# A change to a kernel

A Trainium2 kernel in raw Bass. Each change is traced through the code before it is run; then its result is given, and at the end why.

## The inputs

From the reference program:

~~~python
D_MODEL = 1024
BATCH = 1
SEQ = 512
DEPTH = 1
D_MIX = D_MODEL
HEAD_SIZE = 64
RWKV_DIM = D_MIX // 2
RWKV_HEADS = RWKV_DIM // HEAD_SIZE
POOL_DIM = D_MIX - RWKV_DIM
POOL_WINDOWS = (2, 4, 8, 16)
POOL_GROUPS = len(POOL_WINDOWS)
POOL_GROUP_DIM = POOL_DIM // POOL_GROUPS
DECAY_LORA = max(32, int(round(1.8 * D_MODEL ** 0.5 / 32)) * 32)
AAA_LORA = max(32, int(round(1.8 * D_MODEL ** 0.5 / 32)) * 32)
GATE_LORA = max(32, int(round(0.6 * D_MODEL ** 0.8 / 32)) * 32)
N_DIR = 2
RWKV_IN = 3 * RWKV_DIM + N_DIR * DECAY_LORA + N_DIR * AAA_LORA + GATE_LORA
D_IN = RWKV_IN + POOL_DIM
RWKV_SPLITS = (RWKV_DIM, 2 * RWKV_DIM, 3 * RWKV_DIM,
               3 * RWKV_DIM + N_DIR * DECAY_LORA,
               3 * RWKV_DIM + N_DIR * DECAY_LORA + N_DIR * AAA_LORA)
GN_EPS = 64e-5
RMS_EPS = 1e-5
N_KEYS = 128
N_EXPERTS = N_KEYS * N_KEYS
PEER_HEADS = 8
PEER_TOPK = 16
PEER_QDIM = 256
PEER_KHALF = PEER_QDIM // 2
PEER_BLOCK = 128
CHUNK = 64
N_PREV_CHUNKS = 8
def setup_inputs(seed=0):
    out = dict(first_inputs(seed))
    for name, value in second_inputs(seed + 1).items():
        if name != "x":
            out[name + "_2"] = value
    return out
def setup_inputs(seed=0):
    import zlib
    import numpy as np
    out = dict(_drawn_inputs(seed))
    spreads = {}
    factors = {'k_k': 3.299,
     'ln_x_w': 3.224,
     'ln_x_b': 3.119,
     'n1_g_2': 5.155,
     'n2_g_2': 5.327,
     'rel_bias_2': 4.732,
     'n3_g_2': 7.283,
     'nf_g_2': 2.781}
    for name, (base, spread) in spreads.items():
        noise = np.random.default_rng([zlib.crc32(name.encode()), seed]).standard_normal(out[name].shape)
        drawn = base * np.exp(spread * noise) if base else spread * noise
        out[name] = __import__('jax').numpy.asarray(drawn.astype(out[name].dtype))
    for name, factor in factors.items():
        out[name] = (out[name] * factor).astype(out[name].dtype)
    return out
~~~

## The kernel

This version passes the check below. Parts that the changes do not touch are left out, as marked.

~~~python
import numpy as np
from contextlib import ExitStack
import concourse.bass as bass
from concourse import mybir
F32 = mybir.dt.float32
F32R = mybir.dt.float32r
U32 = mybir.dt.uint32
ALU = mybir.AluOpType
ACT = mybir.ActivationFunctionType
AX = mybir.AxisListType
P = 128
T = 512
TT = T // P
D = 1024
KD = D // P
HEAD = 64
PAIRS = 4
# ... lines 18 to 22 left out
RMS_EPS1 = 1e-5
RMS_EPS2 = 1e-6
N_KEYS = 128
TOPK = 16
PH = 8
SLOTS = PH * TOPK
D_FF = 2816
KF = D_FF // P
# ... lines 31 to 33 left out
DS = bass.ds
B_R, B_K, B_V, B_WD, B_AD, B_GD, B_POOL, N_IN1 = 0, 4, 8, 12, 13, 14, 16, 20
N_SHIFT = 16
GATE_REST = 32
C_QA, C_KA, C_VA, C_QB, C_KB, C_VB, C_QI, C_KI, C_WI, C_GA, C_GB, N_IN2 = 0, 4, 8, 12, 16, 17, 18, 22, 23, 24, 32, 40
# ... lines 39 to 56 left out
class Signals:
    def __init__(self, nc, ctx):
        self.nc, self.used = nc, []
        ctx.callback(self.close)
# ... lines 61 to 66 left out
class Own:
    def __init__(self, eng, sem, base=0):
        self.eng, self.sem, self.base, self.n = eng, sem, base, 0
    def add(self, ins):
        ins.then_inc(self.sem, 1)
        self.n += 1
    def wait(self, back=0):
        self.eng.wait_ge(self.sem, self.base + (self.n - back))
# ... lines 75 to 77 left out
def hold(eng, sem, value, pace):
    eng.wait_ge(sem, value)
    eng.sem_inc(pace, 1)
def bcast(ap, axis, n):
# ... lines 82 to 105 stand in the diff
        w_hi = ctx.enter_context(nc.sbuf_tensor(f"{tag}_w_hi", [P, SLOT, kt, P], F32R))
        w_lo = ctx.enter_context(nc.sbuf_tensor(f"{tag}_w_lo", [P, SLOT, kt, P], F32R))
        out = ctx.enter_context(nc.psum_tensor(f"{tag}_out", [P, RING, T], F32))
        w_in = [signal(f"{tag}_weights{b}") for b in range(SLOT)]
        rounded = signal(f"{tag}_rounded")
        parted = signal(f"{tag}_parted")
        ev = evacuation
# ... lines 113 to 135 stand in the diff
                    sp.dma_start(raw[:, b % SLOT], source(i * RING + (b + SLOT))).then_inc(w_in[b % SLOT], 16)
# ... lines 137 to 186 stand in the diff
    def scalar(self, nc, act, i, b):
        pass
    def vector(self, nc, dve, i, b):
        xb = at_block(self.x, i * RING + b)
# ... lines 191 to 213 stand in the diff
    def scalar(self, nc, act, i, b):
        if b % 2 == 0:
            n = i * (RING // 2) + b // 2
            for first in (C_GA, C_GB):
                g = at_block(self.pr, n + first)
                ins = nc.scalar.activation(g, g, ACT.Sigmoid)
            ins.then_inc(self.half, 1)
    def vector(self, nc, dve, i, b):
        if b % 2:
            n = i * (RING // 2) + b // 2
            dve.wait_ge(self.half, n + 1)
            ga, gb = at_block(self.pr, n + C_GA), at_block(self.pr, n + C_GB)
            nc.vector.tensor_tensor(ga, self.out[:, b - 1], ga, ALU.mult)
# ... lines 227 to 243 stand in the diff
                nc.scalar.activation(sq[:, k], x[:, k], ACT.Square).then_inc(squared, 1)
# ... lines 245 to 254 stand in the diff
                if k % 2:
                    pe.wait_ge(own, 1 + (k + 1) // 2)
                else:
# ... lines 258 to 269 stand in the diff
            for k in range(1, KD, 2):
                nc.vector.tensor_tensor(sq[:, k], x[:, k], x[:, k], ALU.mult).then_inc(own, 1)
            dve.wait_ge(rooted, 1)
# ... lines 273 to 284 stand in the diff
        rest = ctx.enter_context(nc.sbuf_tensor("shift_rest", [P, N_SHIFT], F32))
        q = ctx.enter_context(nc.sbuf_tensor("shift_sum", [P, 4, T], F32))
        factors, kept, added, put, own, pace = (
            signal(f"shift_{n}") for n in ("factors", "kept", "added", "put", "own", "pace"))
        rounds = N_SHIFT // 4
        block = ctx.enter_context(nc.Block())
# ... lines 291 to 293 left out
        def _(dve):
# ... lines 295 to 298 left out
            nc.vector.tensor_scalar(rest[:, :], rest[:, :], -1.0, 1.0, ALU.mult, ALU.add).then_inc(factors, 1)
            with dve.Fori(0, rounds) as i:
                for b in range(4):
                    n = 4 * i + b
                    dve.wait_ge(kept, n + 1)
                    nc.vector.scalar_tensor_tensor(out=q[:, b], in0=cols(n, 0), scalar=mu0[:, DS(n, 1)], in1=q[:, b],
                                                   op0=ALU.mult, op1=ALU.add).then_inc(own, 1)
                for b in range(4):
                    n = 4 * i + b
                    dve.wait_ge(own, n + 4)
                    nc.vector.scalar_tensor_tensor(out=q[:, b], in0=cols(n, 2), scalar=mu1[:, DS(n, 1)], in1=q[:, b],
                                                   op0=ALU.mult, op1=ALU.add).then_inc(added, 1)
# ... lines 311 to 322 left out
def rwkv_operands(nc, q, lora, vec, consts, ar, bk, kk, kd_sum, w_end):
    with ExitStack() as ctx:
        signal = Signals(nc, ctx)
        omk = ctx.enter_context(nc.sbuf_tensor("omk", [P, PAIRS], F32))
        nrm = ctx.enter_context(nc.sbuf_tensor("nrm", [P, T], F32))
        sq = ctx.enter_context(nc.sbuf_tensor("kk_sq", [P, PAIRS, T], F32))
# ... lines 329 to 348 left out
        own = signal("operands_own")
        reset = consts("reset")
        block = ctx.enter_context(nc.Block())
# ... lines 352 to 443 left out
        signal = Signals(nc, ctx)
        def sb(name, *shape):
            return ctx.enter_context(nc.sbuf_tensor(name, [P, 2, PAIRS, *shape], F32))
# ... lines 447 to 460 left out
        own = signal("rec_own")
# ... lines 462 to 471 left out
        for e, name, last in (("a", "WideU", "N2T"), ("v", "WideA", "Y")):
# ... lines 473 to 479 left out
            def _(dve):
                for w in (Vw, Bw, Kw, Aw, Uw, MTw):
                    nc.vector.memset(w[:, :, :, :], 0.0)
            @block.gpsimd
            def _(pool):
                for w in (a_w, b_w, k_w, v_w, Sw, S):
                    nc.gpsimd.memset(w[:, :, :, :], 0.0)
        block = ctx.enter_context(nc.Block())
# ... lines 488 to 711 left out
        signal = Signals(nc, ctx)
# ... lines 713 to 724 left out
        scaled = signal("pool_scaled")
        stored = signal("pool_stored")
        own = signal("pool_own")
        block = ctx.enter_context(nc.Block())
        @block.sync
        def _(sp):
            sp.dma_start(w_sb[:, :, :], pool_w.rearrange("p (g n) -> p g n", g=4)).then_inc(got, 16)
            sp.dma_start(ic[:, :, :], inv_counts.rearrange("p (g n) -> p g n", g=4)).then_inc(got, 16)
            sp.wait_ge(scaled, 4)
            sp.dma_start(y_dram, mixed[:, :, :].rearrange("p g t -> p (g t)")).then_inc(stored, 16)
            sp.wait_ge(stored, 16)
        @block.scalar
        def _(act):
            act.wait_ge(own, 1)
            nc.scalar.copy(wide[:, :, pad:pad + T], p[:, B_POOL:B_POOL + 4, 1:T + 1]).then_inc(padded, 1)
            for g in range(4):
                act.wait_ge(mixed_s, g + 1)
                nc.scalar.activation(mixed[:, g], out[:, g], ACT.Copy, scale=scale[:, g:g + 1]).then_inc(scaled, 1)
# ... lines 743 to 759 left out
        def _(pe):
            pe.wait_ge(got, 32)
            for g in range(4):
                pe.wait_ge(pooled_s, g + 1)
                nc.tensor.matmul(out[:, g], w_sb[:, g], pooled[:, g], start=True, stop=True).then_inc(mixed_s, 1)
def gate_and_bonus(nc, q, kd_sum, g_up, r_k, consts, v, gate_dram, bonus_dram):
    with ExitStack() as ctx:
        signal = Signals(nc, ctx)
# ... lines 768 to 779 left out
        own = signal("gb_own")
        block = ctx.enter_context(nc.Block())
        @block.sync
        def _(sp):
            sp.dma_start(up[:, :, :], g_up.rearrange("p (a n) -> p a n", a=2)).then_inc(got, 16)
            sp.wait_ge(made, PAIRS)
            sp.dma_start(gate_dram, gate[:, :, :].rearrange("p a t -> p (a t)")).then_inc(stored, 16)
            sp.wait_ge(bonuses, PAIRS)
            sp.dma_start(bonus_dram, rk[:, :, :].rearrange("p a t -> p (a t)")).then_inc(stored, 16)
            sp.wait_ge(stored, 32)
        @block.scalar
        def _(act):
            nc.scalar.activation(q[:, B_GD:B_GD + 2], q[:, B_GD:B_GD + 2], ACT.Sigmoid).then_inc(sig, 1)
            nc.scalar.copy(v[:, :, :], q[:, B_V:B_V + PAIRS])
            for p in range(PAIRS):
                act.wait_ge(gates, p + 1)
                nc.scalar.copy(gate[:, p], out[:, 0, p]).then_inc(made, 1)
# ... lines 797 to 809 left out
        def _(dve):
            for p in range(PAIRS):
                nc.vector.scalar_tensor_tensor(out=rk[:, p], in0=q[:, B_R + p], scalar=r_k[:, p:p + 1], in1=kd_sum[:, p],
                                               op0=ALU.mult, op1=ALU.mult).then_inc(rks, 1)
            for p in range(PAIRS):
                dve.wait_ge(sums, p + 1)
                nc.vector.tensor_tensor(rk[:, p], out[:, 1, p], q[:, B_V + p], ALU.mult).then_inc(bonuses, 1)
def head_norm(nc, o, lnw, lnb, consts, saved, y):
    with ExitStack() as ctx:
        signal = Signals(nc, ctx)
        c = ctx.enter_context(nc.sbuf_tensor("centred", [P, PAIRS, T], F32))
        sq = ctx.enter_context(nc.sbuf_tensor("centred_sq", [P, PAIRS, T], F32))
        gate = ctx.enter_context(nc.sbuf_tensor("gate_again", [P, PAIRS, T], F32))
        bonus = ctx.enter_context(nc.sbuf_tensor("bonus_again", [P, PAIRS, T], F32))
        epst = ctx.enter_context(nc.sbuf_tensor("gn_eps", [P, 1], F32))
        out = ctx.enter_context(nc.psum_tensor("gn_out", [P, 2, PAIRS, T], F32))
        got = signal("saved_in")
        added = signal("directions_added")
# ... lines 828 to 831 left out
        own = signal("gn_own")
        block = ctx.enter_context(nc.Block())
        @block.sync
        def _(sp):
            for dst, src in ((gate[:, :, :], saved[0]), (bonus[:, :, :], saved[1]), (y[:, PAIRS:2 * PAIRS], saved[2])):
                sp.dma_start(dst, src.rearrange("p (a t) -> p a t", a=PAIRS)).then_inc(got, 16)
            sp.wait_ge(got, 48)
        @block.tensor
        def _(pe):
            for p in range(PAIRS):
                pe.wait_ge(added, p + 1)
                nc.tensor.matmul(out[:, 0, p], consts("heads"), o[:, 0, p], start=True, stop=True).then_inc(means, 1)
            for p in range(PAIRS):
                pe.wait_ge(squares, p + 1)
                nc.tensor.matmul(out[:, 1, p], consts("heads"), sq[:, p], start=True, stop=True).then_inc(variances, 1)
        @block.scalar
        def _(act):
            act.wait_ge(own, 1)
            for p in range(PAIRS):
                act.wait_ge(variances, p + 1)
                nc.scalar.activation(sq[:, p], out[:, 1, p], ACT.Sqrt, bias=epst[:, 0:1], scale=1.0 / HEAD).then_inc(roots, 1)
# ... lines 853 to 872 left out
def turn(nc, tag, pairs, ident, width=P):
    groups = len(pairs)
    with ExitStack() as ctx:
        signal = Signals(nc, ctx)
# ... lines 877 to 879 left out
        block = ctx.enter_context(nc.Block())
        @block.tensor
        def _(pe):
            for g, (srcs, _) in enumerate(pairs):
                if g >= 4:
                    pe.wait_ge(taken[g % 2], (g - 4) // 2 + 1)
                for j, s in enumerate(srcs):
                    mm = nc.tensor.transpose(out[:, g % 4, j, :], s, ident)
                mm.then_inc(turned, 1)
# ... lines 889 to 905 left out
        signal = Signals(nc, ctx)
        def sb(name, *shape, dt=F32):
            return ctx.enter_context(nc.sbuf_tensor(name, [P, *shape], dt))
# ... lines 909 to 918 left out
        part = sb("cand_part", 2, PH, TOPK, dt=U32)
# ... lines 920 to 936 left out
        total = ctx.enter_context(nc.psum_tensor("expert_total", [P, 2, T], F32))
        keys_in, scored, copied, routed, shifted, exped, own, pace = map(signal, (
            "keys_in", "scores_ready", "scores_copied", "tile_routed", "gate_shifted", "gate_exped", "route_own", "pace"))
# ... lines 940 to 944 left out
        rounds = SLOTS // ROUND
        per_segment = rounds // SEGMENTS
        groups = SLOTS // SLOTS_IN_GROUP
        block = ctx.enter_context(nc.Block())
        @block.sync
        def _(sp):
            sp.dma_start(kT[:, :, :], keys.rearrange("p (a n) -> p a n", n=P)).then_inc(keys_in, 16)
# ... lines 952 to 1051 left out
                def step(ins):
                    ins.then_inc(own, 1)
                    n[0] += 1
                    hold(dve, own, t * per + n[0], pace)
# ... lines 1056 to 1149 left out
        signal = Signals(nc, ctx)
        out = ctx.enter_context(nc.psum_tensor(f"{tag}_back", [P, 4, T], F32))
        turned = signal(f"{tag}_back_turned")
        added = signal(f"{tag}_back_added")
        block = ctx.enter_context(nc.Block())
        @block.tensor
        def _(pe):
            for k in range(KD):
                if k >= 4:
                    pe.wait_ge(added, k - 3)
                for t in range(TT):
                    mm = nc.tensor.transpose(out[:, k % 4, t * P:(t + 1) * P], tok[:, t, k * P:(k + 1) * P], ident)
                mm.then_inc(turned, 1)
        @block.vector
        def _(dve):
            for k in range(KD):
                dve.wait_ge(turned, k + 1)
                nc.vector.tensor_tensor(x[:, k], out[:, k % 4], x[:, k], ALU.add).then_inc(added, 1)
def rope(nc, pr, swap, tables):
    with ExitStack() as ctx:
        signal = Signals(nc, ctx)
# ... lines 1171 to 1175 left out
        free = signal("rope_free")
        own = signal("rope_own")
        rounds = 5
        first = (C_QB, C_QI)
        block = ctx.enter_context(nc.Block())
# ... lines 1181 to 1183 left out
        def _(sp):
            sp.dma_start(tab[:, :, :], tables.rearrange("p (a t) -> p a t", a=2)).then_inc(got, 16)
        @block.tensor
        def _(pe):
            with pe.Fori(0, rounds) as i:
                for b in range(2):
                    pe.wait_ge(free, 2 * i + b + 1)
                    nc.tensor.matmul(out[:, b], swap, blk(b, i), start=True, stop=True).then_inc(swapped, 1)
# ... lines 1192 to 1206 left out
        signal = Signals(nc, ctx)
# ... lines 1208 to 1214 left out
        added = signal("index_added")
        own = signal("index_own")
        pace = signal("index_pace")
        units = [(t, h) for h in range(8) for t in range(1, TT)]
        block = ctx.enter_context(nc.Block())
        @block.tensor
        def _(pe):
            for n, (t, h) in enumerate(units):
                if n >= 4:
                    pe.wait_ge(relus, n - 3)
                rows = slice(HEAD * (h % 2), HEAD * (h % 2) + HEAD)
                keys = P * (t + 1)
                nc.tensor.matmul(out[:, n % 4, 0:keys], pr[rows, C_QI + h // 2, t * P:(t + 1) * P], pr[rows, C_KI, 0:keys],
                                 start=True, stop=True).then_inc(dots, 1)
        @block.scalar
        def _(act):
            for n, (t, h) in enumerate(units):
                act.wait_ge(dots, n + 1)
                if n >= 4:
                    act.wait_ge(added, n - 3)
                keys = P * (t + 1)
                nc.scalar.activation(relu[:, n % 4, 0:keys], out[:, n % 4, 0:keys], ACT.Relu, scale=HEAD ** -0.5).then_inc(relus, 1)
# ... lines 1237 to 1274 left out
def attention(nc, tag, q_of, k_of, v_of, bias_of, ident, o):
    SB, PB = 4, 4
    with ExitStack() as ctx:
        signal = Signals(nc, ctx)
        qs = ctx.enter_context(nc.sbuf_tensor(f"{tag}_q", [P, T], F32))
        ks = ctx.enter_context(nc.sbuf_tensor(f"{tag}_k", [P, T], F32))
        vs = ctx.enter_context(nc.sbuf_tensor(f"{tag}_v", [P, TT, P], F32))
        prob = ctx.enter_context(nc.sbuf_tensor(f"{tag}_p", [P, SB, T], F32))
        pT = ctx.enter_context(nc.sbuf_tensor(f"{tag}_pT", [P, 2, T], F32))
        mx = ctx.enter_context(nc.sbuf_tensor(f"{tag}_mx", [P, SB], F32))
        nm = ctx.enter_context(nc.sbuf_tensor(f"{tag}_nm", [P, SB], F32))
        sm = ctx.enter_context(nc.sbuf_tensor(f"{tag}_sm", [P, SB], F32))
        rc = ctx.enter_context(nc.sbuf_tensor(f"{tag}_rc", [P, SB], F32))
        s_ps = ctx.enter_context(nc.psum_tensor(f"{tag}_s_ps", [P, PB, T], F32))
        t_ps = ctx.enter_context(nc.psum_tensor(f"{tag}_t_ps", [P, 2, T], F32))
        o_ps = ctx.enter_context(nc.psum_tensor(f"{tag}_o_ps", [P, T], F32))
        def sem(name):
            return signal(f"{tag}_{name}")
        qk_in, v_in, scored, biased, shifted, exped, normed = map(
            sem, ("qk_in", "v_in", "scored", "biased", "shifted", "exped", "normed"))
        turned, taken, summed, stored, own, pace = map(sem, ("turned", "taken", "summed", "stored", "own", "pace"))
        units = [(hh, t) for hh in range(2) for t in range(TT)]
        NU = len(units)
        block = ctx.enter_context(nc.Block())
# ... lines 1299 to 1312 left out
        def _(pe):
            pe.sem_inc(turned, SB)
            pe.sem_inc(summed, 2)
            with pe.Fori(0, PAIRS) as i:
                pe.wait_ge(qk_in, i + 1)
                for step in range(NU + 3):
# ... lines 1319 to 1327 left out
                    if 2 <= step < NU + 2:
# ... lines 1329 to 1332 left out
                        for j in range(t + 1):
                            mm = nc.tensor.transpose(t_ps[:, u % 2, j * P:(j + 1) * P], prob[:, u % SB, j * P:(j + 1) * P], ident)
                        mm.then_inc(turned, 1)
                    if 3 <= step:
# ... lines 1337 to 1343 left out
                        for j in range(t + 1):
                            mm = nc.tensor.matmul(o_ps[rows, t * P:(t + 1) * P], vs[:, j, rows], pT[:, u % 2, j * P:(j + 1) * P],
# ... lines 1346 to 1348 left out
        def _(act):
            act.sem_inc(taken, 2)
            act.sem_inc(stored, 1)
            with act.Fori(0, PAIRS) as i:
                for step in range(NU + 2):
                    if step < NU:
# ... lines 1355 to 1358 left out
                        nc.scalar.activation(prob[:, u % SB, 0:keys], prob[:, u % SB, 0:keys], ACT.Exp,
                                             bias=nm[:, u % SB:u % SB + 1], accum_out=sm[:, u % SB:u % SB + 1]).then_inc(exped, 1)
# ... lines 1361 to 1370 left out
        def _(dve):
            dve.sem_inc(biased, PB)
            per = 2 * NU
            with dve.Fori(0, PAIRS) as i:
                n = 0
                for step in range(NU + 1):
# ... lines 1377 to 1391 left out
                    if 1 <= step:
# ... lines 1393 to 1397 left out
                        nc.vector.reciprocal(rc[:, c], sm[:, c]).then_inc(own, 1)
                        n += 1
                        dve.wait_ge(own, per * i + n)
                        nc.vector.tensor_scalar(prob[:, u % SB, 0:keys], prob[:, u % SB, 0:keys], rc[:, c], None,
                                                ALU.mult).then_inc(normed, 1)
                assert n == per
def load(nc, tag, *copies):
    with ExitStack() as ctx:
        signal = Signals(nc, ctx)
        got = signal(f"{tag}_loaded")
        block = ctx.enter_context(nc.Block())
        @block.sync
        def _(sp):
            for dst, src in copies:
                sp.dma_start(dst, src).then_inc(got, 16)
            sp.wait_ge(got, 16 * len(copies))
def parts(nc, ctx, tag, blocks):
    return [ctx.enter_context(nc.sbuf_tensor(f"{tag}_{n}", [P, blocks, T], F32R)) for n in ("hi", "lo")]
def swiglu_ffn(nc, tag, x, weight, consts, w_in, w_out):
    with ExitStack() as ctx:
# ... lines 1418 to 1428 stand in the diff
            for j, b in enumerate(blocks)]
def build(nc, io):
    out = io["out"]
# ... lines 1432 to 1435 left out
    with ExitStack() as whole:
        const_sb = whole.enter_context(nc.sbuf_tensor("const_sb", [P, N_CONST], F32))
        vec_sb = whole.enter_context(nc.sbuf_tensor("vec_sb", [P, N_VEC], F32))
        def consts(name):
            at, n = C_AT[name]
            return const_sb[:, at:at + n]
        def vec(name):
            at, n = V_AT[name]
            return vec_sb[:, at:at + n]
        x = whole.enter_context(nc.sbuf_tensor("x", [P, KD, T], F32))
        load(nc, "start", (const_sb[:, :], io["consts"]), (vec_sb[:, :], io["vec"]), (x[:, :, :], x_in))
        with ExitStack() as s1:
            ar = s1.enter_context(nc.sbuf_tensor("ar", [P, 2, 2, PAIRS, T], F32))
            bk = s1.enter_context(nc.sbuf_tensor("bk", [P, 2, 2, PAIRS, T], F32))
            v = s1.enter_context(nc.sbuf_tensor("v_kept", [P, PAIRS, T], F32))
            w_end = s1.enter_context(nc.sbuf_tensor("w_end", [P, 2, NCHUNK, PAIRS], F32))
# ... lines 1452 to 1460 stand in the diff
                with nc.sbuf_tensor("kd_sum", [P, PAIRS, T], F32) as kd_sum:
                    with nc.sbuf_tensor("kk", [P, PAIRS, T], F32) as kk, nc.sbuf_tensor("lora", [P, 2, PAIRS * P], F32) as lora:
                        load(nc, "lora", (lora[:, :, :], io["lora"].rearrange("p (a n) -> p a n", a=2)))
                        rwkv_operands(nc, q, lora, vec, consts, ar, bk, kk, kd_sum, w_end)
                    gate_and_bonus(nc, q, kd_sum, io["g_up"], vec("r_k"), consts, v, gate_dram, bonus_dram)
            o = ar[:, :, 0]
            recurrence(nc, ar, bk, v, w_end, consts, o)
# ... lines 1468 to 1487 stand in the diff
                return s3.enter_context(nc.sbuf_tensor(name, shape, dt))
            pr = sb("pr", [P, N_IN2, T])
            va, vb, wi = sb("va_tok", [P, TT, PAIRS * P]), sb("vb_tok", [P, TT, P]), sb("wi_tok", [P, TT, 8])
# ... lines 1491 to 1498 stand in the diff
            blk = lambda b: pr[:, b, :].rearrange("p a t -> p (a t)")
            with nc.sbuf_tensor("toeplitz", [P, 8, T], F32) as toe:
                line = io["bias_line"]
                L = line.shape[1]
# ... lines 1503 to 1505 left out
                load(nc, "bias", (toe[:, :, :], bass.AP(lines.tensor, P - 1, [[L - 1, P], [P * L, 8], [1, T]])))
                with nc.Block() as block:
                    @block.vector
                    def _(dve):
                        nc.vector.memset(toe[0:HEAD, :, T - HEAD:T], NEG)
# ... lines 1511 to 1514 left out
            with nc.sbuf_tensor("mask_b", [P, TT, T], F32) as m:
                index_mask(nc, pr, wi, m)
                attention(nc, "attb", lambda i: blk(DS(i + C_QB, 1)), lambda i: pr[:, C_KB, :],
                          lambda i: vb[:, :, :], lambda i, hh, t: m[:, t, 0:P * (t + 1)], consts("ident"), ob)
# ... lines 1519 to 1533 stand in the diff
    head, tok = n // HEAD, n % HEAD
    same = head[:, None] == head[None, :]
    near = (tok[:, None] // SUB) == (tok[None, :] // SUB)
    low = same & (tok[:, None] > tok[None, :])
# ... lines 1538 to 1546 left out
    parts = {
# ... lines 1548 to 1555 left out
    consts = np.concatenate([np.asarray(parts[k], np.float32) for k, _ in CONSTS], axis=1)
# ... lines 1557 to 1565 left out
        for half, sign in ((0, -1), (1, 1)):
# ... lines 1567 to 1577 left out
def _layout(inp):
    a = {k: np.asarray(v) for k, v in inp.items()}
    one = {k: v[0] for k, v in a.items() if v.ndim > 1}
    consts, inv_counts, rope = _shape_constants()
    rw = 12 * P + 2 * P + P + GATE_REST
    w_in = one["w_in"]
    w_in1 = np.concatenate([_widen(w_in[:, :rw], N_SHIFT * P), w_in[:, rw:]], axis=1)
    mu = _widen(one["shift_mu"], N_SHIFT * P)
    vectors = dict(norm1=one["norm1_w"], mu0=mu[0], mu1=mu[1], w0=one["w0"], a0=one["a0"], k_k=one["k_k"], k_a=one["k_a"],
                   r_k=one["r_k"], lnw=one["ln_x_w"], lnb=one["ln_x_b"], pool_scale=one["pool_scale"], norm2=one["norm2_w"],
                   norm_f=a["norm_f_w"], n1=one["n1_g_2"], n2=one["n2_g_2"], n3=one["n3_g_2"], nf=a["nf_g_2"])
    io = {
# ... lines 1590 to 1622 left out
    io = {k: nc.dram_tensor(f"in_{k}", v.shape, mybir.dt.from_np(v.dtype), kind="ExternalInput").ap() for k, v in arrays.items()}
# ... lines 1624 to 1628 left out
~~~

## The check

Each version is built for the chip and then run in the instruction-level simulator with its race detector on. The run must end, and the outputs must be finite and agree with the reference within bounds. A version can fail by a data race, a semaphore race, a deadlock, NaN or inf, wrong values, a read of memory that it has not written, or a refusal by the build. The simulator fills memory that was never written with NaN and refuses most reads of bytes that still belong to an earlier tile.

## Change 1, to the kernel above

~~~diff
--- before.py
+++ after.py
@@ -82,24 +82,18 @@
     dims = [list(x) for x in ap.ap]
     dims.insert(axis, [0, n])
     return bass.AP(ap.tensor, ap.offset, dims)
-def split(nc, tag, src, hi, lo):
-    with ExitStack() as ctx:
-        signal = Signals(nc, ctx)
-        rounded = signal(f"{tag}_rounded")
-        block = ctx.enter_context(nc.Block())
-        n = src.shape[1]
-        @block.scalar
-        def _(act):
-            for k in range(n):
-                nc.scalar.copy(hi[:, k], src[:, k]).then_inc(rounded, 1)
-        @block.vector
-        def _(dve):
-            for k in range(n):
-                dve.wait_ge(rounded, k + 1)
-                nc.vector.tensor_tensor(lo[:, k], src[:, k], hi[:, k].bitcast(F32), ALU.subtract)
 RING = 4
 SLOT = 2
-def gemm(nc, tag, w, kt, rhs, nblocks, evacuation):
+class Operand:
+    def __init__(self, hi, lo, src=None, weight=None):
+        self.hi, self.lo, self.src, self.weight = hi, lo, src, weight
+class Norm:
+    def __init__(self, nc, ctx, tag, x, weight, ones, eps, normed=None, sq=None):
+        def sb(name, *dims):
+            return ctx.enter_context(nc.sbuf_tensor(f"{tag}_{name}", [P, *dims], F32))
+        self.x, self.weight, self.ones, self.eps, self.normed = x, weight, ones, eps, normed
+        self.sq, self.rstd, self.epst = sb("sq", KD, T) if sq is None else sq, sb("rstd", T), sb("eps", 1)
+def gemm(nc, tag, w, kt, operands, nblocks, evacuation, norm=None):
     with ExitStack() as ctx:
         signal = Signals(nc, ctx)
         raw = ctx.enter_context(nc.sbuf_tensor(f"{tag}_w", [P, SLOT, kt, P], F32))
@@ -113,23 +107,47 @@
         ev.out, ev.done, ev.free, ev.own, ev.half = out, signal(f"{tag}_products"), signal(f"{tag}_banks_free"), signal(
             f"{tag}_own"), signal(f"{tag}_half")
         done = ev.done
+        size = 2 if kt <= 8 else 6
+        pieces = [slice(k, min(k + size, kt)) for k in range(0, kt, size)]
+        last = len(pieces) - 1
+        piece_in = [signal(f"{tag}_piece{q}") for q in range(last)] + [w_in[0]]
+        piece_rounded, piece_parted, x_rounded, x_parted = (
+            signal(f"{tag}_{n}") for n in ("piece_rounded", "piece_parted", "x_rounded", "x_parted"))
+        if norm:
+            total = ctx.enter_context(nc.psum_tensor(f"{tag}_total", [P, T], F32))
+            squared, squared_p, added, summed, rooted, scaled = (
+                signal(f"{tag}_{n}") for n in ("squared", "squared_p", "added", "summed", "rooted", "scaled"))
         rounds = nblocks // RING
-        assert rounds * RING == nblocks and rounds > 1
+        assert rounds * RING == nblocks and rounds > 1 and SLOT == 2
         block = ctx.enter_context(nc.Block())
         def source(n):
             return w[DS(n * P, P), :].rearrange("p (k n) -> p k n", n=P)
-        def turns(eng, start, step):
-            for b in range(SLOT):
-                start(b)
-            with eng.Fori(0, rounds - 1) as i:
+        def turns(eng, start, step, first_turn=None):
+            start()
+            if first_turn:
+                first_turn()
+            with eng.Fori(1 if first_turn else 0, rounds - 1) as i:
                 for b in range(RING):
                     step(i, b, True)
             for b in range(RING):
                 step(rounds - 1, b, b + SLOT < RING)
+        def part(high):
+            for q, piece in enumerate(pieces):
+                if operands[0].src is not None:
+                    for k in range(piece.start, piece.stop):
+                        high(operands[0], k, k)
+                high(None, q, None)
+            for o, operand in enumerate(operands[1:]):
+                if operand.src is not None:
+                    for k in range(kt):
+                        high(operand, k, (o + 1) * kt + k)
+            high(None, None, None)
         @block.sync
         def _(sp):
-            def first(b):
-                sp.dma_start(raw[:, b], source(b)).then_inc(w_in[b], 16)
+            def first():
+                for q, piece in enumerate(pieces):
+                    sp.dma_start(raw[:, 0, piece], source(0)[:, piece]).then_inc(piece_in[q], 16)
+                sp.dma_start(raw[:, 1], source(1)).then_inc(w_in[1], 16)
             def step(i, b, more):
                 if more:
                     sp.wait_ge(parted, RING * i + b + 1)
@@ -137,50 +155,150 @@
             turns(sp, first, step)
         @block.tensor
         def _(pe):
-            with pe.Fori(0, rounds) as i:
-                for b in range(RING):
+            def products(i, b, first_turn=False):
+                if first_turn and b == 0:
+                    pe.wait_ge(ev.free, 1)
+                else:
                     pe.wait_ge(parted, RING * i + b + 1)
                     pe.wait_ge(ev.free, RING * i + b + 1)
-                    hi, lo = rhs(b)
-                    s = b % SLOT
-                    for k in range(kt):
-                        nc.tensor.matmul(out[:, b], w_hi[:, s, k], hi[:, k], start=(k == 0), stop=False)
-                        nc.tensor.matmul(out[:, b], w_hi[:, s, k], lo[:, k], start=False, stop=False)
-                        mm = nc.tensor.matmul(out[:, b], w_lo[:, s, k], hi[:, k], start=False, stop=(k == kt - 1))
-                    mm.then_inc(done, 1)
+                operand = operands[b % len(operands)]
+                hi, lo = operand.hi, operand.lo
+                s = b % SLOT
+                for k in range(kt):
+                    if first_turn and b == 0 and k % size == 0:
+                        q = k // size
+                        if q < last:
+                            pe.wait_ge(piece_parted, q + 1)
+                        else:
+                            pe.wait_ge(parted, 1)
+                    if first_turn and b < len(operands) and operand.src is not None:
+                        pe.wait_ge(x_parted, b * kt + k + 1)
+                    nc.tensor.matmul(out[:, b], w_hi[:, s, k], hi[:, k], start=(k == 0), stop=False)
+                    nc.tensor.matmul(out[:, b], w_hi[:, s, k], lo[:, k], start=False, stop=False)
+                    mm = nc.tensor.matmul(out[:, b], w_lo[:, s, k], hi[:, k], start=False, stop=(k == kt - 1))
+                mm.then_inc(done, 1)
+            for b in range(RING):
+                products(0, b, True)
+                if norm and b == 1:
+                    pe.wait_ge(added, KD - 1)
+                    nc.tensor.matmul(total[:, :], norm.ones, norm.sq[:, 0], start=True, stop=True).then_inc(summed, 1)
+            with pe.Fori(1, rounds) as i:
+                for b in range(RING):
+                    products(i, b)
+        @block.gpsimd
+        def _(pool):
+            if norm:
+                for k in range(0, KD, 2):
+                    nc.gpsimd.tensor_tensor(norm.sq[:, k], norm.x[:, k], norm.x[:, k], ALU.mult).then_inc(squared_p, 1)
         @block.scalar
         def _(act):
             def high(n, turn):
                 act.wait_ge(w_in[n % SLOT], 16 * turn)
                 nc.scalar.copy(w_hi[:, n % SLOT], raw[:, n % SLOT]).then_inc(rounded, 1)
+            def first_high(operand, k, _):
+                if operand is None and k is None:
+                    high(1, 1)
+                elif operand is None:
+                    act.wait_ge(piece_in[k], 16)
+                    nc.scalar.copy(w_hi[:, 0, pieces[k]], raw[:, 0, pieces[k]]).then_inc(
+                        piece_rounded if k < last else rounded, 1)
+                elif operand.weight is None:
+                    nc.scalar.copy(operand.hi[:, k], operand.src[:, k]).then_inc(x_rounded, 1)
+                else:
+                    nc.scalar.activation(operand.hi[:, k], operand.src[:, k], ACT.Copy,
+                                         scale=operand.weight[:, k:k + 1]).then_inc(x_rounded, 1)
+            def start():
+                act.sem_inc(ev.free, RING)
+                part(first_high)
+                if norm:
+                    for k in range(1, KD, 2):
+                        nc.scalar.activation(norm.sq[:, k], norm.x[:, k], ACT.Square).then_inc(squared, 1)
             def step(i, b, more):
                 act.wait_ge(done, RING * i + b + 1)
                 ev.scalar(nc, act, i, b)
                 if more:
                     high(b + SLOT, i * (RING // SLOT) + (b // SLOT + 2))
-            act.sem_inc(ev.free, RING)
-            turns(act, lambda b: high(b, 1), step)
+            def first_turn():
+                for b in range(2):
+                    act.wait_ge(done, b + 1)
+                    high(b + SLOT, 2)
+                act.wait_ge(scaled, 1)
+                act.wait_ge(summed, 1)
+                nc.scalar.activation(norm.rstd[:, :], total[:, :], ACT.Sqrt, bias=norm.epst[:, 0:1],
+                                     scale=1.0 / D).then_inc(rooted, 1)
+                for b in range(2):
+                    ev.scalar(nc, act, 0, b)
+                for b in range(2, RING):
+                    step(0, b, True)
+            turns(act, start, step, first_turn if norm else None)
         @block.vector
         def _(dve):
             def low(n, count):
                 dve.wait_ge(rounded, count)
                 nc.vector.tensor_tensor(w_lo[:, n % SLOT], raw[:, n % SLOT], w_hi[:, n % SLOT].bitcast(F32),
                                         ALU.subtract).then_inc(parted, 1)
+            def first_low(operand, k, count):
+                if operand is None and k is None:
+                    low(1, 2)
+                elif operand is None:
+                    dve.wait_ge(*((piece_rounded, k + 1) if k < last else (rounded, 1)))
+                    nc.vector.tensor_tensor(w_lo[:, 0, pieces[k]], raw[:, 0, pieces[k]], w_hi[:, 0, pieces[k]].bitcast(F32),
+                                            ALU.subtract).then_inc(piece_parted if k < last else parted, 1)
+                else:
+                    dve.wait_ge(x_rounded, count + 1)
+                    hi = operand.hi[:, k].bitcast(F32)
+                    if operand.weight is None:
+                        ins = nc.vector.tensor_tensor(operand.lo[:, k], operand.src[:, k], hi, ALU.subtract)
+                    else:
+                        ins = nc.vector.scalar_tensor_tensor(out=operand.lo[:, k], in0=operand.src[:, k],
+                                                             scalar=operand.weight[:, k:k + 1], in1=hi,
+                                                             op0=ALU.mult, op1=ALU.subtract)
+                    ins.then_inc(x_parted, 1)
+            def start():
+                if norm:
+                    nc.vector.memset(norm.epst[:, :], norm.eps).then_inc(scaled, 1)
+                part(first_low)
+                if norm:
+                    n, sq = 0, norm.sq
+                    for width in (4, 2, 1):
+                        if width == 4:
+                            dve.wait_ge(squared_p, KD // 2)
+                            dve.wait_ge(squared, KD // 2)
+                        for k in range(width):
+                            nc.vector.tensor_tensor(sq[:, k], sq[:, k], sq[:, k + width], ALU.add).then_inc(added, 1)
+                            n += 1
+                        if width > 1:
+                            dve.wait_ge(added, n)
             def step(i, b, more):
                 dve.wait_ge(done, RING * i + b + 1)
                 ev.vector(nc, dve, i, b)
                 if more:
                     low(b + SLOT, RING * i + (b + SLOT + 1))
-            turns(dve, lambda b: low(b, b + 1), step)
+            def first_turn():
+                for b in range(2):
+                    low(b + SLOT, b + SLOT + 1)
+                dve.wait_ge(rooted, 1)
+                nc.vector.reciprocal(norm.rstd[:, :], norm.rstd[:, :]).then_inc(scaled, 1)
+                dve.wait_ge(scaled, 2)
+                for b in range(2):
+                    dve.wait_ge(done, b + 1)
+                    ev.vector(nc, dve, 0, b)
+                for b in range(2, RING):
+                    step(0, b, True)
+                    if norm.normed is not None:
+                        for k in range((b - 2) * KD // 2, (b - 1) * KD // 2):
+                            nc.vector.scalar_tensor_tensor(out=norm.normed[:, k], in0=norm.x[:, k], scalar=norm.weight[:, k:k + 1],
+                                                           in1=norm.rstd[:, :], op0=ALU.mult, op1=ALU.mult)
+            turns(dve, start, step, first_turn if norm else None)
 def at_block(x, n):
     return x[:, DS(n, 1), :].rearrange("p a t -> p (a t)")
-class Keep:
-    def __init__(self, dst):
-        self.dst = dst
+class Scale:
+    def __init__(self, dst, scale):
+        self.dst, self.factor = dst, scale
     def scalar(self, nc, act, i, b):
-        nc.scalar.copy(self.dst(i * RING + b), self.out[:, b]).then_inc(self.free, 1)
+        pass
     def vector(self, nc, dve, i, b):
-        pass
+        nc.vector.tensor_tensor(self.dst(i * RING + b), self.out[:, b], self.factor, ALU.mult).then_inc(self.free, 1)
 class AddTo:
     def __init__(self, x, scale=1.0):
         self.x, self.scale = x, scale
@@ -191,23 +309,29 @@
         nc.vector.scalar_tensor_tensor(out=xb, in0=self.out[:, b], scalar=float(self.scale), in1=xb,
                                        op0=ALU.mult, op1=ALU.add).then_inc(self.free, 1)
 class Swiglu:
-    def __init__(self, hi, lo, silu, product):
-        self.hi, self.lo, self.silu, self.product = hi, lo, silu, product
+    def __init__(self, hi, lo, silu, product, scale):
+        self.hi, self.lo, self.silu, self.product, self.factor = hi, lo, silu, product, scale
     def scalar(self, nc, act, i, b):
         if b % 2 == 0:
-            act.wait_ge(self.free, RING * i + b + 1)
-            nc.scalar.activation(self.silu[:, b // 2], self.out[:, b], ACT.Silu).then_inc(self.half, 1)
+            act.wait_ge(self.free, RING * i + (RING + b + 1))
+            silu = self.silu[:, b // 2]
+            nc.scalar.activation(silu, silu, ACT.Silu).then_inc(self.half, 1)
     def vector(self, nc, dve, i, b):
-        if b % 2:
-            n, j = i * (RING // 2) + b // 2, b // 2
+        n, j = i * (RING // 2) + b // 2, b // 2
+        if b % 2 == 0:
+            nc.vector.tensor_tensor(self.silu[:, j], self.out[:, b], self.factor, ALU.mult).then_inc(self.free, 1)
+        else:
+            product = self.product[:, j]
             dve.wait_ge(self.half, n + 1)
-            nc.vector.tensor_tensor(self.product[:, j], self.silu[:, j], self.out[:, b], ALU.mult).then_inc(self.free, 2)
+            nc.vector.tensor_tensor(product, self.out[:, b], self.silu[:, j], ALU.mult).then_inc(self.free, 1)
             dve.wait_ge(self.free, RING * i + (RING + b + 1))
+            nc.vector.tensor_tensor(product, product, self.factor, ALU.mult).then_inc(self.own, 1)
+            dve.wait_ge(self.own, n * 3 + 1)
             hi = at_block(self.hi, n)
-            nc.vector.tensor_copy(hi, self.product[:, j]).then_inc(self.own, 1)
-            dve.wait_ge(self.own, n * 2 + 1)
-            nc.vector.tensor_tensor(at_block(self.lo, n), self.product[:, j], hi.bitcast(F32), ALU.subtract).then_inc(self.own, 1)
-            dve.wait_ge(self.own, n * 2 + 2)
+            nc.vector.tensor_copy(hi, product).then_inc(self.own, 1)
+            dve.wait_ge(self.own, n * 3 + 2)
+            nc.vector.tensor_tensor(at_block(self.lo, n), product, hi.bitcast(F32), ALU.subtract).then_inc(self.own, 1)
+            dve.wait_ge(self.own, n * 3 + 3)
 class Merge:
     def __init__(self, m, pr):
         self.m, self.pr = m, pr
@@ -227,17 +351,15 @@
             nc.vector.tensor_tensor(gb, self.out[:, b], gb, ALU.mult).then_inc(self.free, 2)
             dve.wait_ge(self.free, RING * i + (RING + b + 1))
             nc.vector.tensor_tensor(at_block(self.m, n), ga, gb, ALU.add)
-def rmsnorm(nc, tag, x, weight, ones, eps, out=None, parts=None):
+def rmsnorm(nc, tag, x, weight, ones, eps):
     with ExitStack() as ctx:
         signal = Signals(nc, ctx)
         sq = ctx.enter_context(nc.sbuf_tensor(f"{tag}_sq", [P, KD, T], F32))
         rstd = ctx.enter_context(nc.sbuf_tensor(f"{tag}_rstd", [P, T], F32))
         epst = ctx.enter_context(nc.sbuf_tensor(f"{tag}_eps", [P, 1], F32))
         total = ctx.enter_context(nc.psum_tensor(f"{tag}_total", [P, T], F32))
-        squared, summed, rooted, own, normed, rounded = (
-            signal(f"{tag}_{n}") for n in ("squared", "summed", "rooted", "own", "normed", "rounded"))
+        squared, summed, rooted, own = (signal(f"{tag}_{n}") for n in ("squared", "summed", "rooted", "own"))
         block = ctx.enter_context(nc.Block())
-        dst = sq if out is None else out
         @block.scalar
         def _(act):
             for k in range(0, KD, 2):
@@ -245,10 +367,6 @@
             act.wait_ge(summed, 1)
             act.wait_ge(own, 1)
             nc.scalar.activation(rstd[:, :], total[:, :], ACT.Sqrt, bias=epst[:, 0:1], scale=1.0 / D).then_inc(rooted, 1)
-            if parts:
-                for k in range(KD):
-                    act.wait_ge(normed, k + 1)
-                    nc.scalar.copy(parts[0][:, k], dst[:, k]).then_inc(rounded, 1)
         @block.tensor
         def _(pe):
             for k in range(KD):
@@ -258,12 +376,6 @@
                     pe.wait_ge(squared, k // 2 + 1)
                 mm = nc.tensor.matmul(total[:, :], ones, sq[:, k], start=(k == 0), stop=(k == KD - 1))
             mm.then_inc(summed, 1)
-        @block.gpsimd
-        def _(pool):
-            if parts:
-                for k in range(1, KD, 2):
-                    pool.wait_ge(rounded, k + 1)
-                    nc.gpsimd.tensor_tensor(parts[1][:, k], dst[:, k], parts[0][:, k].bitcast(F32), ALU.subtract)
         @block.vector
         def _(dve):
             nc.vector.memset(epst[:, :], eps).then_inc(own, 1)
@@ -273,12 +385,8 @@
             nc.vector.reciprocal(rstd[:, :], rstd[:, :]).then_inc(own, 1)
             dve.wait_ge(own, 2 + KD // 2)
             for k in range(KD):
-                nc.vector.scalar_tensor_tensor(out=dst[:, k], in0=x[:, k], scalar=weight[:, k:k + 1],
-                                               in1=rstd[:, :], op0=ALU.mult, op1=ALU.mult).then_inc(normed, 1)
-            if parts:
-                for k in range(0, KD, 2):
-                    dve.wait_ge(rounded, k + 1)
-                    nc.vector.tensor_tensor(parts[1][:, k], dst[:, k], parts[0][:, k].bitcast(F32), ALU.subtract)
+                nc.vector.scalar_tensor_tensor(out=x[:, k], in0=x[:, k], scalar=weight[:, k:k + 1],
+                                               in1=rstd[:, :], op0=ALU.mult, op1=ALU.mult)
 def token_shift(nc, p, mu0, mu1):
     with ExitStack() as ctx:
         signal = Signals(nc, ctx)
@@ -1418,11 +1526,11 @@
         a = parts(nc, ctx, f"{tag}_a", KF)
         with ExitStack() as inner:
             h = parts(nc, inner, f"{tag}_h", KD)
-            rmsnorm(nc, f"{tag}_norm", x, weight, consts("ones"), RMS_EPS2, parts=h)
+            norm = Norm(nc, inner, f"{tag}_norm", x, weight, consts("ones"), RMS_EPS2)
             silu = inner.enter_context(nc.sbuf_tensor(f"{tag}_silu", [P, 2, T], F32))
             product = inner.enter_context(nc.sbuf_tensor(f"{tag}_product", [P, 2, T], F32))
-            gemm(nc, f"{tag}_in", w_in, KD, lambda b: h, 2 * KF, Swiglu(*a, silu, product))
-        gemm(nc, f"{tag}_out", w_out, KF, lambda b: a, KD, AddTo(x, 0.5))
+            gemm(nc, f"{tag}_in", w_in, KD, [Operand(*h, x, weight)], 2 * KF, Swiglu(*a, silu, product, norm.rstd[:, :]), norm)
+        gemm(nc, f"{tag}_out", w_out, KF, [Operand(*a)], KD, AddTo(x, 0.5))
 def token_groups(src, blocks, dst):
     n = dst.shape[-1]
     return [([src[:, b, t * P:(t + 1) * P] for t in range(TT)], dst[:, :, j * P:min(n, (j + 1) * P)])
@@ -1452,9 +1560,10 @@
             with nc.sbuf_tensor("p_in", [P, N_IN1, T + 2], F32) as p:
                 with ExitStack() as s0:
                     h = parts(nc, s0, "h1", KD)
-                    rmsnorm(nc, "norm1", x, vec("norm1"), consts("ones"), RMS_EPS1, parts=h)
-                    gemm(nc, "w_in", io["w_in"], KD, lambda b: h, N_IN1,
-                         Keep(lambda n: p[:, DS(n, 1), 1:T + 1].rearrange("p a t -> p (a t)")))
+                    norm = Norm(nc, s0, "norm1", x, vec("norm1"), consts("ones"), RMS_EPS1,
+                                sq=ar[:, 0].rearrange("p a b t -> p (a b) t"))
+                    gemm(nc, "w_in", io["w_in"], KD, [Operand(*h, x, vec("norm1"))], N_IN1,
+                         Scale(lambda n: p[:, DS(n, 1), 1:T + 1].rearrange("p a t -> p (a t)"), norm.rstd[:, :]), norm)
                 token_shift(nc, p, vec("mu0"), vec("mu1"))
                 pool_branch(nc, p, io["pool_w"], io["inv_counts"], vec("pool_scale"), pool_dram)
                 q = p[:, :, 1:T + 1]
@@ -1468,20 +1577,20 @@
             y = s1.enter_context(nc.sbuf_tensor("y", [P, 2 * PAIRS, T], F32))
             head_norm(nc, o, vec("lnw"), vec("lnb"), consts, (gate_dram, bonus_dram, pool_dram), y)
             y_parts = parts(nc, s1, "y", 2 * PAIRS)
-            split(nc, "y", y, *y_parts)
-            gemm(nc, "w_out", io["w_out"], KD, lambda b: y_parts, KD, AddTo(x))
+            gemm(nc, "w_out", io["w_out"], KD, [Operand(*y_parts, y)], KD, AddTo(x))
         with ExitStack() as s2:
             h_tok = s2.enter_context(nc.sbuf_tensor("h_tok", [P, TT, D], F32))
             qT = s2.enter_context(nc.sbuf_tensor("qT", [P, 2 * PH, T], F32))
             with ExitStack() as s0:
                 h2 = s0.enter_context(nc.sbuf_tensor("h2", [P, KD, T], F32))
                 h = parts(nc, s0, "h2", KD)
-                rmsnorm(nc, "norm2", x, vec("norm2"), consts("ones"), RMS_EPS1, out=h2, parts=h)
-                gemm(nc, "wq", io["peer_wq"], KD, lambda b: h, 2 * PH, Keep(lambda n: at_block(qT, n)))
+                norm = Norm(nc, s0, "norm2", x, vec("norm2"), consts("ones"), RMS_EPS1, normed=h2)
+                gemm(nc, "wq", io["peer_wq"], KD, [Operand(*h, x, vec("norm2"))], 2 * PH,
+                     Scale(lambda n: at_block(qT, n), norm.rstd[:, :]), norm)
                 turn(nc, "h", token_groups(h2, range(KD), h_tok), consts("ident"))
             peer(nc, h_tok, qT, io["peer_keys"], consts, io["peer_u"], io["peer_v"])
             add_turned(nc, "peer", x, h_tok, consts("ident"))
-            rmsnorm(nc, "norm_f", x, vec("norm_f"), consts("ones"), RMS_EPS1, out=x)
+            rmsnorm(nc, "norm_f", x, vec("norm_f"), consts("ones"), RMS_EPS1)
         swiglu_ffn(nc, "ffn1", x, vec("n1"), consts, io["ffn1_w_in"], io["ffn1_w_out"])
         with ExitStack() as s3:
             def sb(name, shape, dt=F32):
@@ -1491,8 +1600,9 @@
             oa, ob = sb("oa", [P, PAIRS, T]), sb("ob", [P, PAIRS, T])
             with ExitStack() as s0:
                 h = parts(nc, s0, "h3", KD)
-                rmsnorm(nc, "n2", x, vec("n2"), consts("ones"), RMS_EPS2, parts=h)
-                gemm(nc, "w_in2", io["w_in_2"], KD, lambda b: h, N_IN2, Keep(lambda n: at_block(pr, n)))
+                norm = Norm(nc, s0, "n2", x, vec("n2"), consts("ones"), RMS_EPS2)
+                gemm(nc, "w_in2", io["w_in_2"], KD, [Operand(*h, x, vec("n2"))], N_IN2,
+                     Scale(lambda n: at_block(pr, n), norm.rstd[:, :]), norm)
             rope(nc, pr, consts("swap"), io["rope"])
             turn(nc, "values", token_groups(pr, range(C_VA, C_VA + 4), va) + token_groups(pr, [C_VB], vb)
                  + token_groups(pr, [C_WI], wi), consts("ident"))
@@ -1519,15 +1629,12 @@
             merged = sb("merged", [P, KD, T])
             with ExitStack() as s0:
                 a_parts, b_parts = parts(nc, s0, "oa", PAIRS), parts(nc, s0, "ob", PAIRS)
-                split(nc, "oa", oa, *a_parts)
-                split(nc, "ob", ob, *b_parts)
-                gemm(nc, "branches", io["w_branches"], PAIRS, lambda b: b_parts if b % 2 else a_parts, 2 * KD,
+                gemm(nc, "branches", io["w_branches"], PAIRS, [Operand(*a_parts, oa), Operand(*b_parts, ob)], 2 * KD,
                      Merge(merged, pr))
             m_parts = parts(nc, s3, "merged", KD)
-            split(nc, "merged", merged, *m_parts)
-            gemm(nc, "w_out2", io["w_out_2"], KD, lambda b: m_parts, KD, AddTo(x))
+            gemm(nc, "w_out2", io["w_out_2"], KD, [Operand(*m_parts, merged)], KD, AddTo(x))
         swiglu_ffn(nc, "ffn2", x, vec("n3"), consts, io["ffn2_w_in"], io["ffn2_w_out"])
-        rmsnorm(nc, "nf", x, vec("nf"), consts("ones"), RMS_EPS2, out=x)
+        rmsnorm(nc, "nf", x, vec("nf"), consts("ones"), RMS_EPS2)
         load(nc, "result", (out, x[:, :, :].rearrange("p k t -> p (k t)")))
 def _shape_constants():
     n = np.arange(P)
~~~

### Trace

**Step 1, inventory.**
- `split` and `rhs` go. `Operand` and `Norm` arrive; `Norm` allocates `sq` (or takes one), `rstd`, `eps`.
- `gemm` splits weight block 0 into pieces with semaphores `piece_in`, `piece_rounded`, `piece_parted`. It splits operands inside, under `x_rounded`, `x_parted`. With a norm it adds PSUM bank `total` and six semaphores.
- Turn 0 is peeled on PE always, and on ACT and DVE when a norm is given. Pool squares the even blocks.
- `Keep` becomes `Scale` on DVE. `Swiglu` now reads PSUM only on DVE, with three `own` counts per n.
- `rmsnorm` works only in place.
- Callers pass `Operand` and `Norm`; `w_in` borrows `ar[:, 0]` for `sq`; `wq` gives `normed=h2`.

**Step 2, weight pieces.** kt=8 gives size 2 and pieces 0-2, 2-4, 4-6, 6-8, so last=3. kt=4 gives two pieces. kt=22 gives 0-6, 6-12, 12-18, 18-22.
- `piece_in` ends in `w_in[0]`, so the last piece brings it to 16. The next load of slot 0 brings 32, and `high(2, 2)` waits for 32.
- Can the refill of `raw[:, 0]` catch a piece still being read? SP waits `parted` 1, which comes from DVE's subtraction of the last piece. DVE is a strict FIFO, and each earlier subtraction had waited for its ACT copy. Each piece's DMA has its own semaphore, so no partial counts of the pieces mix.
- Closed by `sp.wait_ge(parted, RING * i + b + 1)`.

**Step 3, operand split.** Both ACT and DVE run `part`: x blocks 0,1, piece 0, x blocks 2,3, piece 1, and so on, then slot 1.
- DVE waits `x_rounded` ≥ count+1. Counts are 0..kt-1 for operand 0 and kt..2kt-1 for operand 1, in ACT's own order.
- PE for b=0 waits `piece_parted` q+1 (or `parted` 1) at k%size==0, then `x_parted` k+1. For `branches`, b=1 waits `x_parted` 4+k+1, the last being 8. For b=2 both parts were already awaited.
- For `ffn_out`, `src` is None. No x copies are issued, no x waits are made, and the data comes from the earlier block.
- A `[P,1]` scale on an `ACT.Copy` is legal for ScalarE. `lo = src*weight - hi` recovers whatever ACT rounded.

**Step 4, slot counts.** `rounded`: last piece 1, `high(1,1)` 2, then 3, 4.
- In `first_turn` DVE runs `low(2,3)` with no wait on `done`. Does it overwrite `w_lo[:, 0]` while PE reads block 0? It waits `rounded` ≥ 3, which ACT raises only after `act.wait_ge(done, 1)`. The same holds for `low(3,4)` and done 2.
- ACT's write of `w_hi[:, 0]` after done 1 cannot meet DVE's read either, since PE had waited on `parted` 1.
- In step(0,2), ACT's turn is 0+1+2=3 and waits 48; DVE runs low(4,5). At i=1, b=0 the turn is 4 and `rounded` is 7. The last round refills only for b=0,1.
- SP covers rounds 0 to rounds-2 and then the tail, the same number of blocks. A non-norm call with 8 blocks has Fori(0,1) on ACT and DVE and Fori(1,2) on PE. These agree.

**Step 5, the norm.** Pool writes `sq` 0,2,4,6, four increments; ACT writes 1,3,5,7, four increments, on separate semaphores.
- DVE waits both at 4. It adds k+4 into 0..3 (added 4, awaited), then 2,3 into 0,1 (6, awaited), then 1 into 0 (7).
- PE waits `added` 7 after block 1 and multiplies by `ones` into `total`. The column sums equal the former eight-step accumulation, apart from rounding.
- `total` is one further bank beside the four of `out`: five of eight. Its single matmul has start=True, which clears only its own bank.
- ACT waits `scaled` 1 (the eps memset) and `summed` 1, then writes `rstd`. DVE waits `rooted`, takes the reciprocal, and waits `scaled` 2 before reading it. The same-engine read-after-write that the Trainium skill's VectorE page calls unsafe is therefore guarded.

**Step 6, does turn 0 deadlock?** ACT needs done 1, done 2 and `summed`. PE supplies these after blocks 0 and 1 and `added` 7. DVE reaches `added` 7 from its start phase, needing ACT's rounding copies, the first weight loads behind them, and the Pool and ACT squares; ACT issues its copies and squares before its first wait on `done`, and Pool and the first loads wait for nothing. PE's block 2 needs `parted` 3 and `free` 3; DVE gives the first before waiting `rooted`, and `free` starts at 4. The cycle is open.

**Step 7, `Scale`.** `free` is first raised by 4 on ACT, and DVE's first increment follows `done`, which follows PE's wait on `free` ≥ 1. Block 4 waits 5, which is exactly DVE's read of bank 0. ACT no longer touches `out` here, so same-bank readers do not meet.

**Step 8, `Swiglu`, i=0.** b=0: DVE writes silu[0], free 5. ACT waits 0+4+0+1=5 and applies Silu in place, half 1. b=1: DVE waits half 1, product, free 6, and waits 6. It scales in place, own 1; copies hi, own 2; lo, own 3; each is awaited.
- b=2: free 7, ACT waits 7, half 2. b=3: free 8, n=1, own 4 to 6. At i=1, n=2, own starts at 7 = 2*3+1.
- Does silu[0] at i=1 overwrite a pending read? The product that reads it was awaited through `free` 6.
- Could ACT's `free` wait stop `high`? DVE's even step needs only `done`, and its `low` follows its vector work, so no circle forms.
- Value: silu(g·r)·u·r, as before.

**Step 9, borrowed and new memory.** `ar[:, 0]` is [P,2,4,T]; merging the middle dims gives eight contiguous T-blocks. `ar` is first used for real in `rwkv_operands`, after the gemm's block has ended. Every `sq` block is written before the tree reads it. `h2` is filled for k 0..3 at b=2 and 4..7 at b=3, before `turn`; `x` is only read meanwhile.

**Step 10, space.** The largest new sum is at `w_in2`: x 16384, pr 81920, va 8192, vb 2048, wi 128, oa and ob 16384, h3 32768, sq 16384, rstd 2048, eps 4, weights 24576. That is 200836, against about 208 KiB usable.
- About 12,000 bytes remain for `const_sb` and `vec_sb`, whose widths are left out. The former `w_out2` point, with `merged` and its parts, already held 198784 beside those constants, so the rise over a fitting state is about 2 KiB.
- `ffn` in: 16384+90112+32768+16384+2048+4+8192+24576 = 190468. `w_in`, with `ar` and `bk`, is about 191 KB. Both are lower.
- The exact constant total cannot be formed, so this remains a small risk.

**Step 11, remaining operands.** Each DVE instruction has at most one PSUM input, and Pool touches SBUF only. In-place `rmsnorm` writes x after `rooted` and own 2+4=6, behind all the squares. The semaphores of one gemm number about 19.

**Step 12, weighing.** No race, miscounted wait or cycle was found. The riskiest new access is DVE's `low` in `first_turn`, overwriting `w_lo` without its own wait on `done`; ACT's `act.wait_ge(done, b + 1)` ahead of `high` closes it through `rounded`. The residual doubt is the unseen size of the constants at `w_in2` and the slight change of rounding. The forecast is a pass.

Verdict before the run: it passes the check (chance of passing: 88 in 100).

### Result

The version passed the check.

## Why change 1 passed

A near version deadlocked:

~~~text
DeadlockException: Deadlock detected!
simulate(): machine quiescent with 10 timeline(s) still parked — deadlock:
  Core 0: ACT waits for DVE, DVE waits for ACT.
  The program has branches, so an instruction said to be still to come may never run.
  Core 0: ACT is stuck at I-5988 (Activation, kernel.py:320): ffn1_in_banks_free (Sem105) is 6 and must be >= 7. DVE I-6115 (TensorTensor, kernel.py:324) would add 1, but comes 1 instruction after I-6113, where DVE is stuck; 9 more instructions would add to it.
[cut]
~~~

From that version to this one:

~~~diff
--- before.py
+++ after.py
@@ -285,7 +285,5 @@
                     ev.vector(nc, dve, 0, b)
                 for b in range(2, RING):
-                    low(b + SLOT, b + SLOT + 1)
-                    dve.wait_ge(done, b + 1)
-                    ev.vector(nc, dve, 0, b)
+                    step(0, b, True)
                     if norm.normed is not None:
                         for k in range((b - 2) * KD // 2, (b - 1) * KD // 2):
~~~

The easiest break is in turn 0 of the ffn1 input gemm. There, ACT's refill of a weight slot comes after a Swiglu wait that only DVE can satisfy.

For b=2, ACT runs `ev.scalar`, which waits for `free` at 0+4+2+1=7, and only then `high(4, 3)`, which raises `rounded` to 5. DVE must therefore run `ev.vector`, which raises `free` from 6 to 7, before `low(4, 5)`, which waits for `rounded` 5. `step(0, b, True)` has that order, because its `ev.vector` stands before its `low`.

The near version called `low(b + SLOT, b + SLOT + 1)` first. Its message says that `ffn1_in_banks_free` is 6 and must be at least 7, and that the adding TensorTensor comes just after the place where DVE is stuck. That place is very likely the wait for `rounded` 5; the printed part does not name it.

Blocks 0 and 1 may keep `low` first, since ACT's `first_turn` also issues both `high` calls before either `ev.scalar`. A `Scale` gemm has an empty `scalar`, so by the code the swapped order would not close this cycle there.

The rule comes from the code and the message: each engine's program meets its waits in order, so two engines must not each put the wait first and the awaited increment second.

On a chip. No chip run of this version is shown, and a pass in the simulator leaves that open.

The trace in hindsight. The forecast was right. Step 8 decided it: it asked whether ACT's `free` wait could stop `high`, and ruled out the circle by DVE's order.

That step is false in one part: "its `low` follows its vector work". For b=0 and 1 of `first_turn`, `low(2, 3)` and `low(3, 4)` come first, and ACT's earlier `high` calls keep that safe. Step 6 looked for a cycle in turn 0 but left out Swiglu's waits, and step 12 named another access as the riskiest.

Step 11 is false: "number about 19". A gemm with a norm and kt=8 has 8+3+4+6=21.

Step 10 rested on left-out constant widths; the pass settles that the space suffices and that the rounding stays within the check.

To carry over. When a loop's first turn is peeled on two engines that wait for each other, compare the order of refill and evacuation on both engines for each peeled block, with the evacuation class that itself waits across engines.
